# A change to a kernel

A Trainium2 kernel in raw Bass. Each change is traced through the code before it is run; then its result is given, and at the end why.

## The inputs

From the reference program:

~~~python
D_MODEL = 1024
BATCH = 1
SEQ = 256
DEPTH = 2
N_MIXERS = 2
HEAD_DIM = 64
N_HEADS = D_MODEL // HEAD_DIM
N_RWKV = (DEPTH + 1) // 2
N_MOBA = DEPTH // 2
DECAY_LORA = max(32, int(round(1.8 * D_MODEL ** 0.5 / 32)) * 32)
AAA_LORA = max(32, int(round(1.8 * D_MODEL ** 0.5 / 32)) * 32)
GATE_LORA = max(32, int(round(0.6 * D_MODEL ** 0.8 / 32)) * 32)
GN_EPS = HEAD_DIM * 1e-5
MOBA_BLOCK = 256
MOBA_TOPK = 3
Q_CHUNK = 128
ROPE_THETA = 10000.0
D_FF = -(-8 * D_MODEL // (3 * 256)) * 256
ALPHA = (2 * DEPTH) ** 0.25
BETA = (8 * DEPTH) ** -0.25
LN_EPS = 1e-5
DEPTH_2 = 1
N_MEM = 256
D_MIX = D_MODEL
ML_HEADS = 4
ML_DH = D_MIX // 2 // ML_HEADS
ML_W = ML_HEADS * ML_DH
ML_CHUNK = 64
CONV_W = 4
FX_HEADS = 8
FX_DH = (D_MIX - ML_W) // FX_HEADS
FX_W = FX_HEADS * FX_DH
Q_BLOCK = 128
X_HEADS = 4
X_DH = D_MODEL // X_HEADS
D_FF_2 = 4 * D_MODEL
EPS = 1e-6
IN_SIZES = (2 * ML_W, ML_W, ML_W, ML_HEADS, ML_HEADS, FX_W, FX_W, FX_W, FX_HEADS)
def setup_inputs(seed=0):
    out = dict(first_inputs(seed))
    for name, value in second_inputs(seed + 1).items():
        if name != "x":
            out[name + "_2"] = value
    return out
def setup_inputs(seed=0):
    import zlib
    import numpy as np
    out = dict(_drawn_inputs(seed))
    spreads = {}
    factors = {'rwkv_w1': 7.351,
     'rwkv_w2': 7.217,
     'rwkv_a0': 5.047,
     'rwkv_k_k': 7.266,
     'rwkv_k_a': 4.284,
     'rwkv_gn_g': 4.895,
     'rwkv_gn_b': 7.794,
     'ml_conv_b_2': 8.0,
     'ml_b_i_2': 64.0,
     'ml_b_f_2': 31.176,
     'fx_b_f_2': 26.648,
     'ln_x_2': 5.053,
     'ln_mem_2': 3.577}
    for name, (base, spread) in spreads.items():
        noise = np.random.default_rng([zlib.crc32(name.encode()), seed]).standard_normal(out[name].shape)
        drawn = base * np.exp(spread * noise) if base else spread * noise
        out[name] = __import__('jax').numpy.asarray(drawn.astype(out[name].dtype))
    for name, factor in factors.items():
        out[name] = (out[name] * factor).astype(out[name].dtype)
    return out
~~~

## The kernel

This version passes the check below. Parts that the changes do not touch are left out, as marked.

~~~python
from contextlib import ExitStack
import numpy as np
import concourse.bass as bass
from concourse import mybir
F32 = mybir.dt.float32
F32R = mybir.dt.float32r
ALU = mybir.AluOpType
ACT = mybir.ActivationFunctionType
AX_X = mybir.AxisListType.X
P = 128
T = 256
TT = T // P
C = 1024
KT = C // P
HD = 64
NEG = -1.0e30
SLAB = 2048
RAW = 3
WS = 3
ALPHA = (2 * 2) ** 0.25
# ... lines 21 to 56 left out
def weight_plan():
# ... lines 58 to 61 left out
    def wide(src, layer, c0, n):
        return [("wide", src, layer, 0, c0 + 256 * i) for i in range(n)]
    def tall(src, layer, n):
        return [("tall", src, layer, 2 * i, 0) for i in range(n)]
    section("rkv", [s for n in range(3) for s in wide("rwkv_w_rkv", n, 0, 4)])
    section("rwkv_o", tall("rwkv_w_o", 0, 4))
    for layer in range(2):
        slabs = []
# ... lines 70 to 88 left out
    slabs = []
# ... lines 90 to 110 left out
    at, out = 0, {}
# ... lines 112 to 123 left out
def build(nc, d, out, upto=99):
    plan, first = weight_plan()
    n_slabs = len(plan)
    with ExitStack() as ctx:
        def sb(name, shape, dt=F32, where=None):
            return (where or ctx).enter_context(nc.sbuf_tensor(name, shape, dt))
        def sem(name):
            return ctx.enter_context(nc.semaphore(name))
        ps = ctx.enter_context(nc.psum_tensor("ps", [P, 8, 512], F32))
        w_raw = sb("w_raw", [P, RAW, SLAB])
        w_hi = sb("w_hi", [P, WS, SLAB], F32R)
        w_lo = sb("w_lo", [P, WS, SLAB], F32R)
        x_tm = sb("x_tm", [P, TT, C])
        mix_hi = sb("mix_hi", [P, KT, T], F32R)
        mix_lo = sb("mix_lo", [P, KT, T], F32R)
# ... lines 139 to 145 stand in the diff
        shift = sb("shift", [P, TT])
        square = sb("square", [P, 4])
# ... lines 148 to 153 left out
        with ExitStack() as a_rw:
# ... lines 155 to 208 left out
            akrk_m = (x_tm[:, :, :].rearrange("p t (h s c) -> p t h s c", h=4, s=2), akrk_b)
        def rc(name, lo=0, n=None):
# ... lines 211 to 218 stand in the diff
        xk_fm = sb("xk_fm", [P, KT, T + 3], where=a_m)
        conv_in = xk_fm
        gsel = sb("gsel", [P, 12, P], F32R, a_m)
        sel = sb("sel", [P, 12], where=a_m)
        gate_w = sb("gate_w", [P, KT, 16], where=a_m)
# ... lines 224 to 228 left out
        with ExitStack() as a:
            hid = sb("hid", [P, 2, 512], where=a)
            act_f = sb("act_f", [P, 2, 512], where=a)
            hid_hi = sb("hid_hi", [P, 2, 512], F32R, a)
            hid_lo = sb("hid_lo", [P, 2, 512], F32R, a)
# ... lines 234 to 274 left out
        hi_done, lo_done, slab_done = sem("hi_done"), sem("lo_done"), sem("slab_done")
# ... lines 276 to 281 left out
        def wait_slab(eng, i, r=0, per=0):
            eng.wait_ge(lo_done, i + 1 + r * per)
# ... lines 284 to 286 left out
        def slab_hi(i):
            return spare_hi[:, :] if i in SPARE else w_hi[:, slot(i), :]
        def slab_lo(i):
            return spare_lo[:, :] if i in SPARE else w_lo[:, slot(i), :]
# ... lines 291 to 301 left out
        def wview(w, kind):
            return w.rearrange("p (k n) -> p k n", k=8 if kind == "wide" else 2)
# ... lines 304 to 321 left out
        yvar_ready, ysd_ready, y_ready, rwkv_lo_done = (
            sem(n) for n in ("yvar_ready", "ysd_ready", "y_ready", "rwkv_lo_done"))
# ... lines 324 to 329 left out
        (C_U0, C_SA0, C_V0, C_SB0, C_ST, C_Y0, C_U1, C_SA1, C_V1, C_SB1, C_Y1) = range(11)
# ... lines 331 to 335 left out
        (S_BON, S_BK, S_AB, S_NT, S_BA0, S_KA0, S_BA1, S_KA1, S_G, S_YT, S_YU) = range(11)
        PAIRS = (S_BA0, S_KA0, S_BA1, S_KA1)
        BY_DVE = (S_AB,) + PAIRS
# ... lines 339 to 364 left out
        side_at = lambda g, k: side_order.index((g, k))
        side_bank = lambda n: 6 + n % 2
        def wait_side(eng, n):
            by_dve = side_order[n][1] in BY_DVE
            count = sum((k in BY_DVE) == by_dve for _, k in side_order[:n + 1])
            eng.wait_ge(side_dve if by_dve else side_act, count)
        MIXES = [("r", 0), ("k", 2), ("w", 1), ("a", 4), ("v", 3), ("g", 5)]
        stat_ready, sd_ready, xn_ready, tr_ready, xfm_ready, xhi_ready, xlo_ready, xtm_ready = (
# ... lines 373 to 380 stand in the diff
            sem(n) for n in ("sel_set", "gsel_set", "gate_w_hi", "gate_w_lo", "row_hi", "row_lo"))
# ... lines 382 to 385 left out
        conv_ready, silu_ready, gate_mm, gate_abs, gate_ln, gate_rows, gate_tr, gate_cols, em_ready = (
            sem(n) for n in ("conv_ready", "silu_ready", "gate_mm", "gate_abs", "gate_ln", "gate_rows", "gate_tr",
# ... lines 388 to 394 stand in the diff
            sem(n) for n in ("residual_ready", "factor_spread", "factor_tr", "factor_set", "factored"))
        zero_set, half_hi = sem("zero_set"), sem("half_hi")
        mem_loaded, final_ready = sem("mem_loaded"), sem("final_ready")
        NORMS = [
            ("mix0", ("ln_mix_g", 0), ("ln_mix_b", 0), 0, True), ("ffn0", ("ln_ffn_g", 0), ("ln_ffn_b", 0), 0, True),
# ... lines 400 to 407 left out
        def k_order(q):
            return [(k, KT * FM_NORMS.index(q) + n + 1) for n, k in enumerate(PARTS_ORDER if q in BY_PARTS else range(KT))]
        def feature_bank(q, k):
            return (6, 7, 0, 1)[k // 2] if q in (0, 2, 7) else 4 + k // 2
        def feature_tile(q, k):
# ... lines 413 to 418 stand in the diff
            at = s0 + (w + 1) * j - (1 if j else 0)
# ... lines 420 to 432 left out
        def tok(t):
            return slice(P * t, P * t + P)
        def pcol(name, n=0):
            return par[:, PCOL[name] + n:PCOL[name] + n + 1]
        def chain(eng, s):
            count = [0]
            def link(ins):
                count[0] += 1
                ins.then_inc(s, 1)
                eng.wait_ge(s, count[0])
# ... lines 443 to 445 left out
        def _(sp):
# ... lines 447 to 460 left out
            def load(i, r=0, per=0):
                if i >= RAW:
                    wait_slab(sp, i - RAW, r, per)
# ... lines 464 to 467 left out
            sp.wait_ge(side_ready, side_at(0, S_BK) + 1)
            load_g(0)
            for g in range(1, 4):
                if g == 3:
                    sp.wait_ge(chain_ready, chain_at(2, C_Y1) + 1)
                    sp.dma_start(x_tm[:, :, :], d["x"]).then_inc(x_loaded, 16)
# ... lines 474 to 477 left out
            sp.wait_ge(rwkv_lo_done, 3)
# ... lines 479 to 490 left out
        def _(act):
            link = chain(act, act_step)
            def hi(i, r=0, per=0):
                if i >= n_slabs:
                    return
                act.wait_ge(raw_loaded[i % RAW], 16 * (i // RAW + 1) + r * (16 * per // RAW))
                if held_before(i) is not None:
                    act.wait_ge(slab_done, held_before(i) + 1 + r * per)
                if i in HALVES:
                    for m in range(2):
                        ins = nc.scalar.copy(halves_placed(slab_hi(i), m), halves_first(w_raw[:, i % RAW, :], m))
                    ins.then_inc(hi_done, 1)
                    return
                nc.scalar.copy(slab_hi(i), w_raw[:, i % RAW, :]).then_inc(hi_done, 1)
# ... lines 505 to 637 left out
            def side_step(g, k):
# ... lines 639 to 655 left out
            def chain_step(g, k):
# ... lines 657 to 691 left out
            def gate_high(g):
                if g:
                    act.wait_ge(side_ready, side_at(g - 1, S_G) + 1)
# ... lines 695 to 720 left out
            for g in range(4):
                for slot in range(SLOTS):
# ... lines 723 to 749 left out
                    elif (g, slot) == (0, 9):
                        take_proj(11)
                    if (g, slot) in HI_HALVES:
                        hi_half(*HI_HALVES[g, slot])
# ... lines 754 to 770 stand in the diff
                hi(refill(i), r, per)
            def deviation(q, t):
                e = NORMS[q][3]
                act.wait_ge(stat_ready, STATS_BEFORE[q] + t + 1)
                nc.scalar.activation(sd[:, t:t + 1], mv[:, t, 1:2], ACT.Sqrt, bias=eps_c[:, e:e + 1]).then_inc(sd_ready, 1)
# ... lines 776 to 780 left out
            def squares_of_half(q, n):
                e = NORMS[q][3]
                act.wait_ge(stat_ready, STATS_BEFORE[q] + n + 2)
# ... lines 784 to 812 left out
            def high_part(k, n):
                nc.scalar.copy(x_hi[:, k:k + n, :], x_fm[:, k:k + n, :]).then_inc(xhi_ready, n)
            def features(q):
                if q not in BY_PARTS:
                    for k in range(KT):
                        to_features(q, k).then_inc(xhi_ready, 1)
# ... lines 819 to 833 left out
            def late_squares(q):
                e, n = NORMS[q][3], FM_NORMS.index(q)
                for t in range(TT):
                    act.wait_ge(xn_rest if t else xn0_ready, n + 1)
                    link(nc.scalar.activation(xn[:, t, :], x_tm[:, t, :], ACT.Square, accum_out=square[:, t:t + 1]))
                    nc.scalar.activation(sd[:, t:t + 1], square[:, t:t + 1], ACT.Identity if q == 7 else ACT.Sqrt,
                                         scale=1.0 / C, bias=eps_c[:, e:e + 1]).then_inc(sd_ready, 1)
            def norm(q, second=None):
# ... lines 842 to 848 left out
                else:
                    act.wait_ge(stat_ready, STATS_BEFORE[q] + 1)
# ... lines 851 to 864 left out
            def load_gain(which, layer, q):
                if q:
                    act.wait_ge(xtm_ready, 2 * q)
                else:
                    act.wait_ge(slab_done, first["rkv"] + 12)
                    act.wait_ge(y_ready, 5)
                for n, s in enumerate(("g", "b")):
                    nc.scalar.dma_start(gain[:, n, :], d[f"{which}_{s}"][layer:layer + 1, :].partition_broadcast(P))\
                        .then_inc(gain_loaded, 16)
            def ffn(name):
                s0, n, h0, per, rounds = FFN[name]
                slabs = per * (2 if name == "ff2" else 3)
# ... lines 877 to 887 stand in the diff
                                after(i, r, slabs)
                        if j == n - 1 and name != "ff2":
                            hi(s0 + 3 * n)
                        act.wait_ge(ffn_taken, h0 + j + 1 + r * per)
                        if j >= 2:
                            act.wait_ge(slab_done, ffn_slabs(name, j - 1)[1] + 1 + r * slabs)
                        nc.scalar.copy(hid_hi[:, j % 2, :], hid[:, j % 2, :]).then_inc(hid_hi_done, 1)
# ... lines 895 to 907 left out
            def take(n, i, dst, scale=1.0):
                act.wait_ge(slab_done, i + 1)
# ... lines 910 to 1182 left out
        def _(dve):
# ... lines 1184 to 1189 left out
            def lo(i, r=0, per=0):
                if i >= n_slabs:
                    return
                dve.wait_ge(hi_done, i + 1 + r * per)
                if i in HALVES:
                    for m in range(2):
                        ins = V.tensor_tensor(halves_placed(slab_lo(i), m), halves_first(w_raw[:, i % RAW, :], m),
                                              halves_placed(slab_hi(i), m).bitcast(F32), ALU.subtract)
                    ins.then_inc(lo_done, 1)
                    return
                V.tensor_tensor(slab_lo(i), w_raw[:, i % RAW, :], slab_hi(i).bitcast(F32),
                                ALU.subtract).then_inc(lo_done, 1)
# ... lines 1202 to 1286 left out
            def mix_out_low(g, k=S_YT):
                wait_side(dve, side_at(g, k))
                f = slice(0, T) if g < 3 else tok(int(k == S_YU))
                V.tensor_tensor(mix_lo[:, 2 * g:2 * g + 2, f], (y_fm if g < 3 else y_last_fm)[:, :, f], mix_hi[:, 2 * g:2 * g + 2, f].bitcast(F32),
                                ALU.subtract).then_inc(rwkv_lo_done, 1)
            def last_statistics(t):
                at = slice(4 * t, 4 * t + 4)
                y, mean, y2 = y_last[:, at, :], last_mean[:, at], y_last_sq[:, at, :]
                dve.wait_ge(chain_taken, chain_at(3, (C_Y0, C_Y1)[t]) + 1)
                link(V.tensor_reduce(mean, y, AX_X, ALU.add))
                link(V.scalar_tensor_tensor(y, along(mean, HD), -1.0 / HD, y, ALU.mult, ALU.add))
                link(V.tensor_tensor(y2, y, y, ALU.mult))
                V.tensor_reduce(last_var[:, at], y2, AX_X, ALU.add).then_inc(yvar_ready, 1)
# ... lines 1300 to 1334 left out
            def take_half_level(g, slot):
                n, dd = slot // 2 + 1, dd_m[g % 2]
                for t in range(TT):
# ... lines 1338 to 1341 left out
                    else:
                        d = dd[:, t, 0].rearrange("p (b a) c -> p a b c", a=2)
                        V.tensor_tensor(d, level_banks(t, 0), d, ALU.add).then_inc(inv_taken[t], 1)
# ... lines 1345 to 1368 left out
            for g in range(4):
                for slot in range(SLOTS):
# ... lines 1371 to 1393 left out
                    if g < 3:
                        if slot == 0:
                            decays(g + 1)
                        elif slot == 1:
                            modified_k(g + 1)
                        elif slot == 4:
                            a_tilde(g + 1)
# ... lines 1401 to 1414 stand in the diff
            def add_product(src, scale, t, n, last_slab, product, base=0):
                if t and n:
                    dve.wait_ge(slab_done, last_slab + 1)
                else:
                    dve.wait_ge(bank_done, 3 * (product - 1) + 2 * t + n + 1)
                at = src[:, t, 512 * n:512 * n + 512]
                if product == 7:
# ... lines 1422 to 1430 stand in the diff
                if NORMS[q][4] and t == 0:
                    link(ins)
                    ins = V.scalar_tensor_tensor(shift[:, t:t + 1], mv[:, t, 0:1], -1.0, rstd[:, t:t + 1],
# ... lines 1434 to 1453 left out
            def low_part(q, k, n, ready):
                dve.wait_ge(xhi_ready, KT * FM_NORMS.index(q) + ready)
                V.tensor_tensor(x_lo[:, k:k + n, :], x_fm[:, k:k + n, :], x_hi[:, k:k + n, :].bitcast(F32), ALU.subtract)\
                 .then_inc(xlo_ready, n)
            def features(q, ks=range(KT)):
                if q not in BY_PARTS:
                    g_at = NORMS[q][1]
                    for k in ks:
                        dve.wait_ge(xhi_ready, KT * FM_NORMS.index(q) + 2 * (k // 2) + 2)
                        V.scalar_tensor_tensor(x_lo[:, k, :], feature_tile(q, k), pcol(g_at[0], g_at[1] + k),
                                               x_hi[:, k, :].bitcast(F32), ALU.mult, ALU.subtract).then_inc(xlo_ready, 1)
# ... lines 1465 to 1479 left out
            def norm(q, scale, last_slab, product):
                base = 0 if q else 2
# ... lines 1482 to 1486 left out
                if q == 2:
                    scales(q, 0)
                    link(add_product(x_tm, scale, 1, 0, last_slab, product, base))
                else:
# ... lines 1491 to 1500 stand in the diff
                    V.tensor_scalar(xn[:, 1, at], x_tm[:, 1, at], mv[:, 1, 0:1], rstd[:, 1:2], ALU.subtract, ALU.mult)\
                     .then_inc(ready, 1)
                features(4 if q == 3 else q)
            def sums_and_features(q, last_slab, product, second):
# ... lines 1505 to 1509 left out
                add_product(x_tm, 1.0, 0, 1, last_slab, product).then_inc(xn0_ready, 1)
                add_product(x_tm, 1.0, 1, 0, last_slab, product).then_inc(xn_dve, 1)
# ... lines 1512 to 1514 left out
                add_product(x_tm, 1.0, 1, 1, last_slab, product).then_inc(xn_rest, 1)
# ... lines 1516 to 1518 left out
            def last_norm(last_slab, product):
# ... lines 1520 to 1524 left out
                add_product(x_tm, 1.0, 0, 1, last_slab, product).then_inc(stat_ready, 1)
                add_product(x_tm, 1.0, 1, 0, last_slab, product).then_inc(stat_ready, 1)
                scales(8, 0)
                dve.wait_ge(gain_loaded, 16 * 9)
                result(0, slice(0, C))
                add_product(x_tm, 1.0, 1, 1, last_slab, product).then_inc(stat_ready, 1)
# ... lines 1531 to 1558 stand in the diff
                        dve.wait_ge(hid_hi_done, h0 + j + 1 + r * per)
                        V.tensor_tensor(hid_lo[:, j % 2, :], hid[:, j % 2, :], hid_hi[:, j % 2, :].bitcast(F32),
                                        ALU.subtract).then_inc(hid_ready, 1)
                        if j == n - 1 and name != "ff2":
# ... lines 1563 to 1608 left out
            dve.wait_ge(xtm_ready, 2)
# ... lines 1610 to 1614 left out
            def rope(g, n):
# ... lines 1616 to 1623 left out
                V.tensor_tensor(dst[:, :, :], dst[:, :, :], rt[:, :, :], ALU.add).then_inc(rope_done, 1)
# ... lines 1625 to 1858 left out
        def _(pe):
            def three(out, hi_l, lo_l, hi_r, lo_r, start, stop):
                nc.tensor.matmul(out, hi_l, hi_r, start=start, stop=False)
                nc.tensor.matmul(out, hi_l, lo_r, start=False, stop=False)
                return nc.tensor.matmul(out, lo_l, hi_r, start=False, stop=stop)
            def wide_fm(i, hi_x, lo_x, bank, r=0, per=0):
                wait_slab(pe, i, r, per)
                wh, wl = wview(slab_hi(i), "wide"), wview(slab_lo(i), "wide")
                for m in range(2):
                    for k in range(KT):
                        f = slice(P * m, P * m + P)
# ... lines 1870 to 1876 stand in the diff
                    wait_slab(pe, i)
                wh, wl = wview(slab_hi(i), "wide"), wview(slab_lo(i), "wide")
                for n, (k, count) in enumerate(order):
                    if half and n == KT // 2:
# ... lines 1881 to 1891 stand in the diff
                wh, wl = wview(slab_hi(i), "wide"), wview(slab_lo(i), "wide")
# ... lines 1893 to 1897 left out
                last.then_inc(slab_done, 1)
            def tall_unit(i, hi_x, lo_x, start, stop, t, n, base=0):
                wh, wl = wview(slab_hi(i), "tall"), wview(slab_lo(i), "tall")
                for k in range(2):
                    f, c = slice(P * t, P * t + P), slice(512 * n, 512 * n + 512)
                    last = three(ps[:, base + 2 * t + n, :], hi_x[:, k, f], lo_x[:, k, f], wh[:, k, c], wl[:, k, c],
                                 start and k == 0, stop and k == 1)
                if t and n:
# ... lines 1906 to 1916 stand in the diff
                for _ in range(n):
                    mm(z[:, 0:P], ident, ident, start=True, stop=True)
# ... lines 1919 to 1922 left out
            for i in range(4):
                if i:
                    wide_fm(i, mix_hi, mix_lo, i % 4)
                else:
                    wide_as_ready(i, mix_hi, mix_lo, 0, [(k, k // 4 + 1) for k in range(KT)], mix_lo_done,
                                  half=first_lo)
# ... lines 1929 to 1939 left out
            def free_side(n):
                if n >= 2:
                    wait_side(pe, n - 2)
                return ps[:, side_bank(n), :]
# ... lines 1944 to 1947 left out
            def side_step(g, k):
# ... lines 1949 to 1979 left out
                else:
                    pe.wait_ge(y_ready, g + 1 + (k == S_YU))
# ... lines 1982 to 2032 left out
            def chain_step(g, k):
# ... lines 2034 to 2045 left out
                elif k in (C_SA0, C_SA1, C_SB0, C_SB1):
                    half = halves_of(int(k in (C_SB0, C_SB1)))
# ... lines 2048 to 2064 left out
                else:
# ... lines 2066 to 2071 left out
                    pe.wait_ge(chain_taken, chain_at(g, (C_SB0, C_SB1)[t]) + 1)
# ... lines 2073 to 2117 left out
            def v_part(n):
# ... lines 2119 to 2121 left out
                wh, wl = wview(slab_hi(i), "wide"), wview(slab_lo(i), "wide")
                last = three(ps[:, v_bank(i), T * t:T * t + T], mix_hi[:, k, tok(t)], mix_lo[:, k, tok(t)], wh[:, k, :], wl[:, k, :],
                             k == 0, k == KT - 1)
                if t and k == KT - 1:
                    last.then_inc(slab_done, 1)
            def value_parts(slot, t):
# ... lines 2128 to 2139 stand in the diff
                                pe.wait_ge(inv_taken[t], SLOTS * g)
                        else:
                            pe.wait_ge(inv_taken[t], SLOTS * g + slot)
                        if slot % 2:
                            pe.wait_ge(turned_taken[t], (NL - 1) * g + n)
# ... lines 2145 to 2153 stand in the diff
                                    last = nc.tensor.transpose(level(slice(0, P), 2 * f + j, 1),
                                                               dd[here, t, 0, 2 * j:2 * j + 2, :].rearrange("p h c -> p (h c)"),
# ... lines 2156 to 2175 left out
            def out_unit(i, t, n):
                wait_slab(pe, first["rwkv_o"] + i)
                wh, wl = (wview(z(first["rwkv_o"] + i), "tall") for z in (slab_hi, slab_lo))
                f, c = tok(t), slice(512 * n, 512 * n + 512)
                for k in range(2):
                    last = three(ps[:, 2 + 2 * t + n, :], mix_hi[:, 2 * i + k, f], mix_lo[:, 2 * i + k, f], wh[:, k, c], wl[:, k, c],
                                 i == 0 and k == 0, i == 3 and k == 1)
                if t and n:
                    last.then_inc(slab_done, 1)
                elif i == 3:
                    last.then_inc(bank_done, 1)
            units = [(i, t, n) for i in range(3) for t in range(TT) for n in range(2)]
            side_step(3, S_BK)
            chain_step(3, C_U0)
# ... lines 2190 to 2217 stand in the diff
                    if t == 0 and k == 0:
                        pe.wait_ge(xn0_ready, n + 1)
                    if t and k == 0 and q in BY_PARTS:
                        pe.wait_ge(xn_first, BY_PARTS.index(q) + 1)
                    if t and k == (2 if q in BY_PARTS else 0):
# ... lines 2223 to 2228 stand in the diff
                        last.then_inc(tr_ready, 1)
            def transposes(q, waits=((0, 0), (0, 0), (0, 0))):
                for t in range(TT):
# ... lines 2232 to 2238 stand in the diff
                pe.wait_ge(*b_ready)
# ... lines 2240 to 2273 stand in the diff
                    for j in range(FFN_PEEL, FFN_PEEL + per):
                        step(j, r)
                for j in range(FFN_PEEL + per * rounds, n + 1):
                    step(j)
            def project(n, i, wide, order=None, late=None):
# ... lines 2279 to 2285 stand in the diff
                pe.wait_ge(p_ready, u + 1)
                for n, (c0, tq, tk) in enumerate(BLOCKS[kind]):
                    at = (0 if tk == 0 else (P if kind == "causal" else T)) + P * tq if kind == "full" else P * n
                    last = nc.tensor.transpose(ps[:, 4 + u % 4, at:at + P], s[:, u % 4, c0:c0 + P], ident)
                last.then_inc(pt_ready, 1)
            pe.wait_ge(rwkv_lo_done, 1)
# ... lines 2292 to 2298 stand in the diff
            def moba_scores(g):
# ... lines 2300 to 2312 left out
            def moba_outputs(g):
                bank = 3 if g < 3 else 4
# ... lines 2315 to 2363 left out
            moba_unit(3, 1, 0)
# ... lines 2365 to 2371 stand in the diff
                for k in range(KT):
                    last = three(ps[0:36, 3, 0:T], gate_hi[:, k, :], gate_lo[:, k, :], x_hi[:, k, :], x_lo[:, k, :],
# ... lines 2374 to 2553 left out
def lay_out(inputs):
    a = {k: np.ascontiguousarray(v) for k, v in inputs.items()}
    plan, _ = weight_plan()
    slabs = np.empty((len(plan), P, SLAB), np.float32)
    for i, (kind, src, layer, r0, c0) in enumerate(plan):
# ... lines 2559 to 2599 left out
~~~

## The check

Each version is built for the chip and then run in the instruction-level simulator with its race detector on. The run must end, and the outputs must be finite and agree with the reference within bounds. A version can fail by a data race, a semaphore race, a deadlock, NaN or inf, wrong values, a read of memory that it has not written, or a refusal by the build. The simulator fills memory that was never written with NaN and refuses most reads of bytes that still belong to an earlier tile.

## Change 1, to the kernel above

~~~diff
--- before.py
+++ after.py
@@ -139,7 +139,7 @@
         cols_b, n_b = const_columns("base")
         base_c = sb("base_c", [P, n_b])
         par = sb("par", [P, N_PARAMS])
-        stats = sb("stats", [P, TT, 2, 6])
+        stats = sb("stats", [P, 6, 6])
         mv = sb("mv", [P, TT, 2])
         sd = sb("sd", [P, TT])
         rstd = sb("rstd", [P, TT])
@@ -211,8 +211,8 @@
             at, m = cols_r[name]
             return rw_c[:, at + lo:at + (n or m)]
         a_m = ctx.enter_context(ExitStack())
-        x_hi = sb("x_hi", [P, KT, T], F32R, a_m)
-        x_lo = sb("x_lo", [P, KT, T], F32R, a_m)
+        x_both = sb("x_both", [P, 2, KT, T], F32R, a_m)
+        x_hi, x_lo = x_both[:, 0, :, :], x_both[:, 1, :, :]
         xn = sb("xn", [P, TT, C], where=a_m)
         x_fm = sb("x_fm", [P, KT, T], where=a_m)
         gain = sb("gain", [P, 2, C], where=a_m)
@@ -373,8 +373,8 @@
             sem(n) for n in ("stat_ready", "sd_ready", "xn_ready", "tr_ready", "xfm_ready", "xhi_ready",
                              "xlo_ready", "xtm_ready"))
         gain_loaded = sem("gain_loaded")
-        ffn_act, ffn_taken, hid_hi_done, hid_ready = (
-            sem(n) for n in ("ffn_act", "ffn_taken", "hid_hi_done", "hid_ready"))
+        ffn_act, ffn_taken, hid_hi_done, hid_ready, up_summed, gate_summed = (
+            sem(n) for n in ("ffn_act", "ffn_taken", "hid_hi_done", "hid_ready", "up_summed", "gate_summed"))
         p_taken = sem("p_taken")
         late_loaded = sem("late_loaded")
         sel_set, gsel_set, gate_w_hi, gate_w_lo, row_hi, row_lo = (
@@ -388,7 +388,7 @@
                              "gate_cols", "em_ready"))
         row_ready, row_taken, w_ready, ml_var, ml_sd, ml_ready, ml_tr, ml_fm = (
             sem(n) for n in ("row_ready", "row_taken", "w_ready", "ml_var", "ml_sd", "ml_ready", "ml_tr", "ml_fm"))
-        bank_done = sem("bank_done")
+        bank_done, piece_done, piece_taken = sem("bank_done"), sem("piece_done"), sem("piece_taken")
         rstd_ready, xn0_ready, xn_first, xn_dve, xn_rest = (
             sem(n) for n in ("rstd_ready", "xn0_ready", "xn_first", "xn_dve", "xn_rest"))
         residual_ready, factor_spread, factor_tr, factor_set, factored = (
@@ -413,6 +413,11 @@
             return ps[:, feature_bank(q, k), T * (k % 2):T * (k % 2) + T]
         FFN = {"ffn0": (first["ffn0"], 11, 0, 2, 3), "ffn1": (first["ffn1"], 11, 11, 2, 3), "ff2": (first["ff2"], 16, 22, 6, 2)}
         FFN_PEEL = 3
+        FOLDS_BEFORE = {"ffn0": 0, "ffn1": 10, "ff2": 20}
+        def up_banks(name, j, m):
+            return 4 + 2 * (j % 2 if name == "ff2" else m)
+        def both_parts(bank):
+            return ps[:, bank:bank + 2, :].rearrange("p m (s c) -> p m c s", s=2)
         def ffn_slabs(name, j):
             s0, n = FFN[name][:2]
             w = 1 if name == "ff2" else 2
@@ -754,17 +759,18 @@
             side_step(3, S_BK)
             gate_high(3)
             for k in LAST_CHAIN:
+                if k == C_ST:
+                    side_step(2, S_YT)
                 chain_step(3, k)
-                if k == C_ST:
+                if k == C_V0:
+                    side_step(3, S_G)
+                elif k == C_ST:
                     hi(first["rwkv_o"] + WS)
                 elif k == C_U1:
                     last_deviation(0)
-                elif k == C_SA1:
-                    side_step(3, S_G)
                 elif k == C_V1:
-                    side_step(2, S_YT)
+                    hi(first["rwkv_o"] + 1 + WS)
             side_step(3, S_YT)
-            hi(first["rwkv_o"] + 1 + WS)
             last_deviation(1)
             side_step(3, S_YU)
             def after(i, r=0, per=0):
@@ -877,11 +883,15 @@
                 def step(j, r=0):
                     up, down = ffn_slabs(name, j)
                     if j < n:
-                        act.wait_ge(slab_done, up[0] + 1 + r * slabs)
-                        if h0 + j >= 2:
-                            act.wait_ge(ffn_taken, h0 + j - 1 + r * per)
-                        nc.scalar.activation(act_f[:, j % 2, :], ps[:, 4 + 2 * (j % 2), :],
-                                             ACT.Relu if name == "ff2" else ACT.Silu).then_inc(ffn_act, 1)
+                        kind = ACT.Relu if name == "ff2" else ACT.Silu
+                        if j == n - 1:
+                            act.wait_ge(slab_done, up[0] + 1)
+                            act.wait_ge(ffn_taken, h0 + j - 1)
+                            nc.scalar.activation(act_f[:, j % 2, :], ps[:, up_banks(name, j, 0), :], kind).then_inc(ffn_act, 1)
+                        else:
+                            act.wait_ge(up_summed, FOLDS_BEFORE[name] + j + 1 + r * per)
+                            nc.scalar.activation(act_f[:, j % 2, :], (hid if name == "ff2" else act_f)[:, j % 2, :], kind)\
+                             .then_inc(ffn_act, 1)
                         late = [i for i in up if name == "ff2" or j == n - 1 and i + WS > down + 1]
                         for i in up:
                             if i not in late:
@@ -1401,14 +1411,14 @@
                     if g and slot == 8:
                         y_variance(g - 1)
             gate_low(3)
+            mix_out_low(2)
+            last_statistics(0)
             lo(first["rwkv_o"] + WS)
-            last_statistics(0)
             last_outputs(0)
-            mix_out_low(2)
+            lo(first["rwkv_o"] + 1 + WS)
             last_statistics(1)
             mix_out_low(3)
             last_outputs(1)
-            lo(first["rwkv_o"] + 1 + WS)
             mix_out_low(3, S_YU)
             def after(i, r=0, per=0):
                 lo(refill(i), r, per)
@@ -1422,9 +1432,11 @@
                     return V.scalar_tensor_tensor(at, ps[:, base + 2 * t + n, :], rstd[:, t:t + 1], at, ALU.mult, ALU.add)
                 return V.scalar_tensor_tensor(at, at, scale, ps[:, base + 2 * t + n, :], ALU.mult, ALU.add)
             def half_statistics(t, n):
-                return V.bn_stats(stats[:, t, n, :], x_tm[:, t, 512 * n:512 * n + 512])
-            def mean_variance(t):
-                V.bn_aggr(mv[:, t, :], stats[:, t, :, :].rearrange("p a b -> p (a b)")).then_inc(stat_ready, 1)
+                return V.bn_stats(stats[:, 2 * t + n, :], x_tm[:, t, 512 * n:512 * n + 512])
+            def quarter_statistics(n):
+                return V.bn_stats(stats[:, 2 + n, :], x_tm[:, 1, T * n:T * n + T])
+            def mean_variance(t, chunks=2):
+                V.bn_aggr(mv[:, t, :], stats[:, 2 * t:2 * t + chunks, :].rearrange("p a b -> p (a b)")).then_inc(stat_ready, 1)
             def scales(q, t):
                 dve.wait_ge(sd_ready, 2 * q + t + 1)
                 ins = V.reciprocal(rstd[:, t:t + 1], sd[:, t:t + 1])
@@ -1491,10 +1503,22 @@
                     add_product(x_tm, scale, 1, 0, last_slab, product, base)
                     scales(q, 0)
                     dve.wait_ge(rstd_ready, 2 * q + 1)
-                half_statistics(1, 0)
-                link(add_product(x_tm, scale, 1, 1, last_slab, product, base))
-                link(half_statistics(1, 1))
-                mean_variance(1)
+                if q in (1, 3):
+                    quarter_statistics(0)
+                    quarter_statistics(1)
+                    for n in range(2):
+                        dve.wait_ge(piece_done, 2 * (q // 2) + n + 1)
+                        at = x_tm[:, 1, 512 + T * n:512 + T * n + T]
+                        V.tensor_tensor(at, at, ps[:, 6 + n, 0:T], ALU.add).then_inc(piece_taken, 1)
+                        dve.wait_ge(piece_taken, 2 * (q // 2) + n + 1)
+                        last = quarter_statistics(2 + n)
+                    link(last)
+                    mean_variance(1, 4)
+                else:
+                    half_statistics(1, 0)
+                    link(add_product(x_tm, scale, 1, 1, last_slab, product, base))
+                    link(half_statistics(1, 1))
+                    mean_variance(1)
                 scales(q, 1)
                 dve.wait_ge(rstd_ready, 2 * q + 2)
                 for at, ready in ((slice(0, 256), xn_first), (slice(256, 512), xn_dve), (slice(512, C), xn_rest)):
@@ -1531,28 +1555,46 @@
                 scales(8, 1)
                 for n in range(2):
                     result(1, slice(512 * n, 512 * n + 512))
+            def add_last_half(layer, slabs_before):
+                dve.wait_ge(xtm_ready, 2 + 4 * layer)
+                dve.wait_ge(slab_done, slabs_before)
+                at = x_tm[:, 1, 512:C]
+                V.scalar_tensor_tensor(at, at, ALPHA, ps[:, 3, :], ALU.mult, ALU.add)
             def ffn(name):
                 s0, n, h0, per, rounds = FFN[name]
                 slabs = per * (2 if name == "ff2" else 3)
                 def step(j, r=0):
                     up, down = ffn_slabs(name, j)
+                    if j == n - 1 and name != "ff2":
+                        add_last_half(int(name[-1]), up[0])
                     if j < n:
                         late = [i for i in up if name == "ff2" or j < n - 1 or i + WS > down + 1]
+                        if j < n - 1:
+                            dve.wait_ge(slab_done, up[0] + 1 + r * slabs)
+                            if h0 + j >= 2:
+                                dve.wait_ge(hid_hi_done, h0 + j - 1 + r * per)
+                            total = (hid if name == "ff2" else act_f)[:, j % 2, :].rearrange("p (m c) -> p m c", m=2)
+                            V.tensor_reduce(total, both_parts(up_banks(name, j, 0)), mybir.AxisListType.X, ALU.add).then_inc(up_summed, 1)
                         for i in up:
                             if i not in late:
                                 after(i)
                         if j == n - 1 and name != "ff2":
                             lo_half(s0 + 3 * n, 0)
                         dve.wait_ge(slab_done, up[-1] + 1 + r * slabs)
+                        other = hid[:, j % 2, :]
+                        if j == n - 1:
+                            dve.wait_ge(hid_hi_done, h0 + j - 1)
+                            other = ps[:, up_banks(name, j, len(up) - 1), :]
+                        elif name != "ff2":
+                            V.tensor_reduce(hid[:, j % 2, :].rearrange("p (m c) -> p m c", m=2), both_parts(up_banks(name, j, 1)),
+                                            mybir.AxisListType.X, ALU.add).then_inc(gate_summed, 1)
+                            dve.wait_ge(gate_summed, FOLDS_BEFORE[name] + j + 1 + r * per)
                         dve.wait_ge(ffn_act, h0 + j + 1 + r * per)
-                        if h0 + j >= 2:
-                            dve.wait_ge(hid_hi_done, h0 + j - 1 + r * per)
                         if name == "ff2":
-                            V.scalar_tensor_tensor(hid[:, j % 2, :], ps[:, 4 + 2 * (j % 2), :], 0.0, act_f[:, j % 2, :],
+                            V.scalar_tensor_tensor(hid[:, j % 2, :], other, 0.0, act_f[:, j % 2, :],
                                                    ALU.max, ALU.mult).then_inc(ffn_taken, 1)
                         else:
-                            V.tensor_tensor(hid[:, j % 2, :], act_f[:, j % 2, :], ps[:, 5 + 2 * (j % 2), :],
-                                            ALU.mult).then_inc(ffn_taken, 1)
+                            V.tensor_tensor(hid[:, j % 2, :], act_f[:, j % 2, :], other, ALU.mult).then_inc(ffn_taken, 1)
                         if j < n - 1 and name != "ff2":
                             for i in late:
                                 after(i, r, slabs)
@@ -1870,7 +1912,39 @@
                         last = three(ps[:, bank, T * m:T * m + T], wh[:, k, f], wl[:, k, f], hi_x[:, k, :], lo_x[:, k, :],
                                      k == 0, k == KT - 1)
                 last.then_inc(slab_done, 1)
-            def wide_as_ready(i, hi_x, lo_x, bank, order, x_ready, late=None, half=None):
+            def folded(bank, wh, wl, k, start, stop):
+                nc.tensor.matmul(ps[:, bank, :].rearrange("p (s c) -> p s c", s=2), wh, x_both[:, :, k, :], start=start, stop=False)
+                return nc.tensor.matmul(ps[:, bank, 0:T], wl, x_hi[:, k, :], start=False, stop=stop)
+            def wide_folded(i, bank, r, per):
+                wait_slab(pe, i, r, per)
+                wh, wl = wview(slab_hi(i), "wide"), wview(slab_lo(i), "wide")
+                for m in range(2):
+                    f = slice(P * m, P * m + P)
+                    for k in range(KT):
+                        last = folded(bank + m, wh[:, k, f], wl[:, k, f], k, k == 0, k == KT - 1)
+                last.then_inc(slab_done, 1)
+            def folded_as_ready(i, bank, order, late=None):
+                wait_slab(pe, i)
+                wh, wl = wview(slab_hi(i), "wide"), wview(slab_lo(i), "wide")
+                for n, (k, count) in enumerate(order):
+                    if late and n == 2:
+                        transposed(late, 1, range(4, KT))
+                    pe.wait_ge(xhi_ready, count)
+                    for m in range(2):
+                        f = slice(P * m, P * m + P)
+                        if n == 0:
+                            nc.tensor.matmul(ps[:, bank + m, 0:T], wh[:, k, f], x_hi[:, k, :], start=True, stop=False)
+                        nc.tensor.matmul(ps[:, bank + m, 0:T], wl[:, k, f], x_hi[:, k, :], start=False, stop=False)
+                    pe.wait_ge(xlo_ready, count)
+                    for m in range(2):
+                        f = slice(P * m, P * m + P)
+                        if n == 0:
+                            last = nc.tensor.matmul(ps[:, bank + m, T:2 * T], wh[:, k, f], x_lo[:, k, :], start=False, stop=False)
+                        else:
+                            last = nc.tensor.matmul(ps[:, bank + m, :].rearrange("p (s c) -> p s c", s=2), wh[:, k, f],
+                                                    x_both[:, :, k, :], start=False, stop=n == KT - 1)
+                last.then_inc(slab_done, 1)
+            def wide_as_ready(i, hi_x, lo_x, bank, order, x_ready, hi_ready=None, late=None, half=None):
                 if half:
                     pe.wait_ge(half, 1)
                 else:
@@ -1881,11 +1955,16 @@
                         wait_slab(pe, i)
                     if late and n == 2:
                         transposed(late, 1, range(4, KT))
-                    pe.wait_ge(x_ready, count)
+                    pe.wait_ge(hi_ready or x_ready, count)
                     for m in range(2):
-                        f = slice(P * m, P * m + P)
-                        last = three(ps[:, bank, T * m:T * m + T], wh[:, k, f], wl[:, k, f], hi_x[:, k, :], lo_x[:, k, :],
-                                     n == 0 and m == 0, n == KT - 1 and m == 1)
+                        o, f = ps[:, bank, T * m:T * m + T], slice(P * m, P * m + P)
+                        nc.tensor.matmul(o, wh[:, k, f], hi_x[:, k, :], start=n == 0 and m == 0, stop=False)
+                        nc.tensor.matmul(o, wl[:, k, f], hi_x[:, k, :], start=False, stop=False)
+                    if hi_ready:
+                        pe.wait_ge(x_ready, count)
+                    for m in range(2):
+                        last = nc.tensor.matmul(ps[:, bank, T * m:T * m + T], wh[:, k, P * m:P * m + P], lo_x[:, k, :],
+                                                start=False, stop=n == KT - 1 and m == 1)
                 last.then_inc(slab_done, 1)
             def wide_tm(i, hi_x, lo_x, bank):
                 wait_slab(pe, i)
@@ -1906,11 +1985,23 @@
                     last.then_inc(slab_done, 1)
                 elif stop:
                     last.then_inc(bank_done, 1)
-            def tall(i, hi_x, lo_x, start, r=0, per=0):
+            def tall(i, hi_x, lo_x, start, r=0, per=0, ends=False):
                 wait_slab(pe, i, r, per)
                 for t in range(TT):
                     for n in range(2):
-                        tall_unit(i, hi_x, lo_x, start, False, t, n)
+                        tall_unit(i, hi_x, lo_x, start, ends and t == 1 and n == 1, t, n)
+            def end_in_pieces(slabs):
+                for n in range(2):
+                    for s, (i, hi_x, lo_x) in enumerate(slabs):
+                        wh, wl = wview(slab_hi(i), "tall"), wview(slab_lo(i), "tall")
+                        for k in range(2):
+                            c = slice(512 + T * n, 512 + T * n + T)
+                            last = three(ps[:, 6 + n, 0:T], hi_x[:, k, tok(1)], lo_x[:, k, tok(1)], wh[:, k, c], wl[:, k, c],
+                                         s == 0 and k == 0, s == 1 and k == 1)
+                        if n:
+                            last.then_inc(slab_done, 1)
+                    if n == 0:
+                        last.then_inc(piece_done, 1)
             mm = nc.tensor.matmul
             fence = chain(pe, pe_step)
             def warm(z, n):
@@ -2128,12 +2219,15 @@
                 n0 = 2 * sum(V_PARTS[:slot]) + t * V_PARTS[slot]
                 for part in range(n0, n0 + V_PARTS[slot]):
                     v_part(part)
+            SLOT_ORDER = (((0, False), (1, False), (0, True), (1, True)), ((0, False), (1, False)))
             for g in range(4):
                 for slot in range(SLOTS):
                     n, dd = slot // 2 + 1, dd_m[g % 2]
                     links = chain_steps(g, slot)
-                    for t in range(TT):
-                        if slot == 0:
+                    for t, turning in SLOT_ORDER[slot % 2]:
+                        if turning:
+                            pass
+                        elif slot == 0:
                             pe.wait_ge(near_taken[t], g + 1)
                             wait_side(pe, side_at(g, S_NT))
                             if g:
@@ -2145,9 +2239,11 @@
                         blocks = [(2 * j + (f ^ x), f, halves_of(f), halves_of(f ^ x)) for j in range(2) for x in range(2) for f in range(2)]
                         level = lambda rows, b, at: ps[rows, 2 + 2 * t + b // 2, 2 * HB * at + HB * (b % 2):2 * HB * at + HB * (b % 2) + HB]
                         crossed = lambda h, f: 2 * f + h // 2
-                        if slot % 2 == 0:
+                        if slot % 2 == 0 and not turning:
                             for h, f, here, there in blocks:
                                 mm(level(there, crossed(h, f), 0), nt_m[here, t, h], dd[here, t, 0, h], start=True, stop=True)
+                            continue
+                        if slot % 2 == 0:
                             for j in range(2):
                                 for f in range(2):
                                     here = halves_of(f)
@@ -2190,28 +2286,25 @@
             for t in range(TT):
                 pe.wait_ge(inv_taken[t], SLOTS * 4)
             pe.wait_ge(rwkv_lo_done, 2)
-            for k, unit in zip((C_SA0, C_V0, C_SB0, C_ST, C_Y0, C_U1, C_SA1), units):
+            for k, unit in zip((C_SA0, C_V0, C_SB0, C_ST, C_Y0, C_U1, C_SA1, C_V1, C_SB1, C_Y1), units):
+                if k == C_SB0:
+                    side_step(3, S_G)
+                elif k == C_SB1:
+                    pe.wait_ge(rwkv_lo_done, 3)
                 out_unit(*unit)
+                if k == C_ST:
+                    side_step(2, S_YT)
                 chain_step(3, k)
-            side_step(3, S_G)
-            out_unit(*units[7])
-            chain_step(3, C_V1)
-            side_step(2, S_YT)
-            chain_step(3, C_SB1)
-            warm(free_side(side_at(3, S_YT)), 7)
-            pe.wait_ge(rwkv_lo_done, 3)
-            out_unit(*units[8])
-            chain_step(3, C_Y1)
             side_step(3, S_YT)
-            for unit in units[9:]:
+            for unit in units[10:]:
                 out_unit(*unit)
-            for t in range(TT):
-                if t:
-                    side_step(3, S_YU)
-                    warm(ps[:, side_bank(side_at(3, S_YT)), :], 4)
-                pe.wait_ge(rwkv_lo_done, 4 + t)
-                for n in range(2):
-                    out_unit(3, t, n)
+            pe.wait_ge(rwkv_lo_done, 4)
+            out_unit(3, 0, 0)
+            side_step(3, S_YU)
+            out_unit(3, 0, 1)
+            pe.wait_ge(rwkv_lo_done, 5)
+            for n in range(2):
+                out_unit(3, 1, n)
             def transposed(q, t, ks):
                 n, src = FM_NORMS.index(q), x_tm if q in (6, 7) else xn
                 for k in ks:
@@ -2223,6 +2316,8 @@
                         pe.wait_ge(xn_dve, n + 1)
                     if t and k == 4:
                         pe.wait_ge(xn_rest, n + 1)
+                    if q in (1, 4) and t == 0 and k in (4, 6):
+                        pe.wait_ge(piece_taken, 2 * (q // 4) + (k - 4) // 2 + 1)
                     at = T * (k % 2) + P * t
                     last = nc.tensor.transpose(ps[:, feature_bank(q, k), at:at + P], src[:, t, P * k:P * k + P], ident)
                     if t:
@@ -2232,7 +2327,7 @@
                     warm(ps[:, waits[t][0], :], waits[t][1])
                     transposed(q, t, range(KT))
                 warm(ps[:, waits[2][0], :], waits[2][1])
-            def last_two(a, b, hi_a, lo_a, hi_b, lo_b, b_ready, q=None):
+            def last_two(a, b, hi_a, lo_a, hi_b, lo_b, b_ready, q=None, pieces=False):
                 wait_slab(pe, a)
                 for n in range(2):
                     tall_unit(a, hi_a, lo_a, False, False, 0, n)
@@ -2240,34 +2335,39 @@
                 wait_slab(pe, b)
                 for n in range(2):
                     tall_unit(b, hi_b, lo_b, False, True, 0, n)
-                for n in range(2):
+                for n in range(1 if pieces else 2):
                     tall_unit(a, hi_a, lo_a, False, False, 1, n)
                     if q and n:
                         transposed(q, 0, range(KT))
                         transposed(q, 1, range(4))
                     tall_unit(b, hi_b, lo_b, False, True, 1, n)
+                if pieces:
+                    end_in_pieces(((a, hi_a, lo_a), (b, hi_b, lo_b)))
             def ffn(name, q):
                 s0, n, h0, per, rounds = FFN[name]
                 slabs = per * (2 if name == "ff2" else 3)
                 def step(j, r=0):
                     up, down = ffn_slabs(name, j)
                     if j < n:
-                        if h0 + j >= 2:
-                            pe.wait_ge(ffn_taken, h0 + j - 1 + r * per)
                         for m, i in enumerate(up):
+                            ahead = j - 2 if name == "ff2" else j - 1
+                            if ahead >= 0:
+                                pe.wait_ge(gate_summed if m else up_summed, FOLDS_BEFORE[name] + ahead + 1 + r * per)
                             if j == 0 and m == 0:
-                                wide_as_ready(i, x_hi, x_lo, 4, k_order(q), xlo_ready, q if q == 7 else None)
+                                folded_as_ready(i, up_banks(name, j, m), k_order(q), q if q == 7 else None)
+                            elif j < n - 1:
+                                wide_folded(i, up_banks(name, j, m), r, slabs)
                             else:
-                                wide_fm(i, x_hi, x_lo, 4 + 2 * (j % 2) + m, r, slabs)
+                                wide_fm(i, x_hi, x_lo, up_banks(name, j, m))
                     view = lambda w, j: w[:, (j - 1) % 2, :].rearrange("p (k n) -> p k n", k=2)
                     if 0 < j < n - 1:
                         pe.wait_ge(hid_ready, h0 + j + r * per)
-                        tall(down, view(hid_hi, j), view(hid_lo, j), j == 1, r, slabs)
+                        tall(down, view(hid_hi, j), view(hid_lo, j), j == 1, r, slabs, name != "ff2" and j == n - 2)
                     if j == n:
                         before = ffn_slabs(name, n - 1)[1]
                         pe.wait_ge(hid_ready, h0 + n - 1)
                         last_two(before, down, view(hid_hi, n - 1), view(hid_lo, n - 1), view(hid_hi, n), view(hid_lo, n),
-                                 (hid_ready, h0 + n))
+                                 (hid_ready, h0 + n), pieces=name != "ff2")
                 for j in range(FFN_PEEL):
                     step(j)
                 with pe.Fori(0, rounds) as r:
@@ -2279,7 +2379,7 @@
                 if n >= 3:
                     pe.wait_ge(p_taken, max(n - 2, P_FIRST["x_q"]) if n >= P_FIRST["x_q"] else n - 2)
                 if order:
-                    wide_as_ready(i, x_hi, x_lo, n % 3, order, xlo_ready, late)
+                    wide_as_ready(i, x_hi, x_lo, n % 3, order, xlo_ready, xhi_ready, late)
                 else:
                     wide(i, x_hi, x_lo, n % 3)
             def p_transposes(u, s, kind):
@@ -2292,7 +2392,7 @@
             pe.wait_ge(chain_taken, chain_at(3, C_Y1) + 1)
             transposes(0, ((0, 8), (3, 4), (0, 0)))
             ffn("ffn0", 0)
-            transposes(1, ((0, 0), (1, 8), (1, 1)))
+            transposes(1, ((0, 0), (1, 6), (1, 1)))
             def moba_project(g, n):
                 i = 3 * g + n
                 project(i, first["qkv"] + i, wide_tm if n == 2 else wide_fm, None if i else k_order(1))
@@ -2365,7 +2465,7 @@
             moba_unit(3, 1, 1)
             transposes(2, ((5, 0), (5, 6), (5, 1)))
             ffn("ffn1", 2)
-            transposes(4, ((0, 0), (1, 8), (1, 1)))
+            transposes(4, ((0, 0), (1, 6), (1, 1)))
             def gates():
                 pe.wait_ge(xlo_ready, KT * FM_NORMS.index(4) + KT)
                 pe.wait_ge(gate_w_lo, 1)
~~~

### Trace

1. Hunks in order.
- `stats` becomes `[P, 6, 6]`.
- `x_hi` and `x_lo` become views of `x_both`.
- New semaphores: `up_summed`, `gate_summed`, `piece_done`, `piece_taken`.
- `FOLDS_BEFORE`, `up_banks` and `both_parts` are added.
- ACT's last-chain loop moves `S_G`, `S_YT` of group 2 and one `hi`.
- ACT's ffn step reads folded sums in `act_f`/`hid`.
- DVE's last group moves `mix_out_low(2)` and a `lo`.
- `quarter_statistics` is added, and the norm has a branch for q in (1, 3).
- DVE's ffn gains `add_last_half` and folds by `tensor_reduce`.
- PE gains `folded`, `wide_folded` and `folded_as_ready`, and `wide_as_ready` is split.
- `tall(ends)`, `end_in_pieces` and `last_two(pieces)` change banks 3, 6 and 7.
- PE's inverse slots use `SLOT_ORDER`, and the out-unit interleave changes.
- `transposed` waits on `piece_taken`, and warm counts drop.

2. Space. `stats` goes from 2·2·6 = 24 floats to 36 per partition, which is 48 bytes more. `x_both` is 2·8·256 floats, the same as the two old tensors together. The growth is small; the sum is not made here.

3. Statistics slots. With `2 * t + n`, t=0 uses slots 0 and 1, and t=1 uses 2 and 3, or 2 to 5 with quarters. `mean_variance(1, 4)` takes `stats[:, 2:6]`. Four quarters of 256 cover the 1024 columns, so the shapes agree.

4. Does the moved rwkv tail cycle? PE emits `S_G` of 3 before the SB0 unit and `S_YT` of 2 before chain ST. ACT takes `S_G` after V0 and `S_YT` of 2 before chain ST, the same relative order as before. DVE's `mix_out_low(2)` waits only on the latter and gives `rwkv_lo_done` its third count. PE asks for 3 at SB1, unit 8, `(2,0,0)`, after ST. ACT's `hi(first["rwkv_o"] + WS)` needs the first out slab, whose unit 3 stands before chain ST on PE. The next `hi` follows V1, and unit 7 precedes chain V1. No cycle shows in the printed lines; the chain-step bodies are left out.

5. `SLOT_ORDER`. On even slots the two plain passes run first, with their waits, and `continue`. The turning passes follow with `pass` in place of those same waits, already executed earlier on the same queue. The rest of the turning branch is partly unprinted and is not judged.

6. Are the folded groups right in PSUM? `folded` starts over all 512 columns with `x_both[:, :, k, :]`, a `[P, 2, 256]` moving operand, and then adds `wl·x_hi` to columns 0:256. In `folded_as_ready` at n=0, `start=True` on 0:T clears the whole bank's bits, as the Trainium skill's PSUM page says of the zero region on trn2. The `x_lo` product into T:2T with `start=False` therefore overwrites. The two m values use separate banks. Columns 0:T receive hi·hi + lo·hi and T:2T receive hi·lo, so their sum is the wanted product.

7. Fold banks. In ffn0/ffn1, m=0 uses banks 4,5 and m=1 uses 6,7. At j=1 PE waits `up_summed` ≥ 1 and `gate_summed` ≥ 1. At j=5 (r=1, j=3 in the body) the wait is 3 + 2 = 5, the folds of 0 to 4. At j=10 it is 10, all folds. ffn1 adds 10. In ff2, j=2 waits 20 + 1 and reuses banks 4,5. Each reuse is covered by the fold that read the bank. At j=0 of ffn0 the features sit in banks 6,7,0,1, and the gate slab overwrites 6,7 only after every `xlo_ready` count.

8. Fold operands. `both_parts` gives `[P, 2, 256, 2]`, reduced over the last dimension into `[P, 2, 256]` fp32 in SBUF. That is one PSUM input on VectorE, at the cost of one instruction. WAR on `act_f`/`hid`: DVE waits `hid_hi_done` at h0+j-1, and that copy waited `ffn_taken` of j-2. At ffn1's j=0 the parity-0 predecessor is ffn0's j=10, whose `hid_hi_done` of 11 DVE had already awaited. The gate fold followed by the multiply is closed by the `gate_summed` wait on DVE's own increment.

9. `add_last_half`. For j=10, `up[0]` = s0+29, and `slab_done` ≥ s0+29 covers the tall of step 9 (slab s0+28), which ended bank 3's group through `ends`. Later products of that half go to banks 6 and 7. Reading bank 3 there is ordered.

10. `end_in_pieces` writes `ps[:, 6 + n, 0:T]`. Bank 6 held the j=10 gate product, read by the DVE multiply before `hid_ready` h0+11, which PE awaits as `b_ready`. So the overwrite is ordered. Now the increments, for n=0 and then n=1:
- n=0: both slabs run, no `slab_done`; after the inner loop `if n == 0: last.then_inc(piece_done, 1)` gives `piece_done` = 1.
- n=1: `if n: last.then_inc(slab_done, 1)` fires for each of the two slabs; `piece_done` gets nothing.

11. Does the consumer ask for more? For q=1 DVE loops n in range(2) on `dve.wait_ge(piece_done, 2 * (q // 2) + n + 1)`. At n=0 this needs 1, which is met. At n=1 it needs 2. After ffn0 only one increment has been issued. The name is new in this diff, so no unchanged left-out line can raise it; the only `then_inc(piece_done` is the one in step 10.

12. Could the second increment come from ffn1? Its `end_in_pieces` would bring the count to 2. Following PE: after `ffn("ffn0", 0)` it runs `transposes(1, ...)`. In `transposed`, with q=1, t=0 and k=6, it waits `piece_taken` ≥ 2. `piece_taken` is raised only by DVE's addition after each `piece_done` wait, so it stands at 1. PE also needs `xn_first` or `xn_rest` of the same norm, which DVE produces later. PE cannot reach ffn1. DVE waits on PE's ffn1 and PE waits on DVE's second piece.

13. Remaining places. `bank_done` still gets t=1,n=0 once through `range(1 if pieces else 2)`. `slab_done` still rises twice at the end. `wide_as_ready` with `hi_ready` waits `xhi_ready` before the hi products and `xlo_ready` before the lo ones. These close.

14. Weighing. Everything before the end of ffn0 traces clean in the printed lines. The `piece_done` shortfall does not depend on timing: one increment is issued against a wait for two in the first layer, and PE is stuck behind the same norm. The forecast is a hang at norm 1, where the simulator stops.

Verdict before the run: it deadlocks (chance of passing: 3 in 100).

### Result

The version deadlocked.

~~~text
DeadlockException: Deadlock detected!
simulate(): machine quiescent with 53 timeline(s) still parked — deadlock:
  core 0 I-11805: parked on SemWait { wait: SyncWait { sync_type: semaphore, id: 104, ant_name: Some("lo_done"), wait_mode: sem_ge_reg, wait_value: None, wait_reg: Some("SP_tmp_130") }, receive_overhead_ns: 0 }
  core 0 I-2062: parked on SemWait { wait: SyncWait { sync_type: semaphore, id: 180, ant_name: Some("xlo_ready"), wait_mode: sem_ge_imm, wait_value: Some(16), wait_reg: None }, receive_overhead_ns: 8 }
  core 0 I-2952: parked on SemWait { wait: SyncWait { sync_type: semaphore, id: 225, ant_name: Some("piece_done"), wait_mode: sem_ge_imm, wait_value: Some(2), wait_reg: None }, receive_overhead_ns: 7 }
[cut]
~~~

## Trying a fix

Steps 10 to 12 found this fault. The DVE line of the message, `piece_done` at least 2, is the n = 1 wait of norm 1. The `xlo_ready` wait for 16 likely stands behind that norm, and SP's `lo_done` wait too; the list is cut. The repair must wait on a count that PE raises.

~~~diff
--- before.py
+++ after.py
@@ -1508,5 +1508,8 @@
                     quarter_statistics(1)
                     for n in range(2):
-                        dve.wait_ge(piece_done, 2 * (q // 2) + n + 1)
+                        if n:
+                            dve.wait_ge(slab_done, last_slab + 1)
+                        else:
+                            dve.wait_ge(piece_done, q // 2 + 1)
                         at = x_tm[:, 1, 512 + T * n:512 + T * n + T]
                         V.tensor_tensor(at, at, ps[:, 6 + n, 0:T], ALU.add).then_inc(piece_taken, 1)
~~~

`piece_done` now needs 1 in norm 1 and 2 in norm 3, one increment per layer. The second piece waits for `slab_done` at `last_slab + 1`, the count the undivided half used; slab b raises it on its last matmul into bank 7. `piece_taken` still rises twice, as `transposed` expects. No instruction or byte is added. The risk is a later fault that the hang hid, in the moba or ff2 parts or in the numbers, since nothing past norm 1 has run. Chance of passing: 85 in 100.

The patched version passed the check.

The run confirms the cause and the patch, in the simulator and its race detector; the patched version was not run on a chip. The patch cures the fault and adds no order beyond need: the first piece is still added while PE works on the second, and `slab_done` at `last_slab + 1` comes from the last matmul of that second piece. The calls of `norm` that pass `last_slab` are left out; that it names the last slab rests on the undivided half, which waited for the same count. Nothing of the change is given up, and the same line serves norm 3. The change's other hunks passed only together.

## Why change 1 failed

A wait is met only if as many increments as it names can come without the waiter first getting past that wait. That follows from the semaphore counts in the code. Before the change, `add_product` took the half (1, 1) whole and waited for `slab_done` at `last_slab + 1`, which the last slab's final matmul raises, so no second signal was needed. A chip would hang too: the Trainium skill's page on debugging hangs lists unsatisfiable semaphore waits among the causes.

The trace in hindsight. The forecast was right, by the right cause. Steps 10 to 12 decided it, and they hold. Step 12's place for PE is sound by the code, though the cut message does not show it. Step 4 rests partly on left-out chain-step bodies, step 5 on the unprinted turning branch, and step 9 on the left-out end of `ffn_slabs`. Step 10 follows bank 6 and leaves bank 7 unsaid; PE's wait for `gate_summed` 10 before the last gate product covers it. The patched version keeps the folds, banks and reordered tail unaltered, so the simulator accepts them there.

To carry over. When a change splits a product into pieces with a new semaphore, count the increments per layer at the producer, piece by piece, against each value the consumer waits for, and note which piece signals through a different semaphore.
